# A change to a kernel

A Trainium2 kernel in Tile. Each change is traced through the code before it is run; then its result is given, and at the end why.

## The inputs

From the reference program:

~~~python
D_MODEL = 1024
BATCH = 1
SEQ = 1024
DEPTH = 1
HEAD_DIM = 64
ATTN_WIDTH = D_MODEL // 2
N_ATTN_HEADS = ATTN_WIDTH // HEAD_DIM
N_KV_HEADS = 2
GQA_GROUP = N_ATTN_HEADS // N_KV_HEADS
KV_WIDTH = N_KV_HEADS * HEAD_DIM
N_BRANCH = 3
MLP_WIDTH = D_MODEL - ATTN_WIDTH
MLP_GROUP_DIM = 64
N_MLP_GROUPS = MLP_WIDTH // MLP_GROUP_DIM
MIX_WIDTH = ATTN_WIDTH + MLP_WIDTH
IN_SIZES = (ATTN_WIDTH, KV_WIDTH, KV_WIDTH, KV_WIDTH, KV_WIDTH, KV_WIDTH, KV_WIDTH,
            N_BRANCH * N_ATTN_HEADS, MLP_WIDTH, MLP_WIDTH)
IN_WIDTH = sum(IN_SIZES)
CMP_LEN = 32
CMP_STRIDE = 16
CMP_HIDDEN = 256
SLC_LEN = 64
SLC_TOPK = 16
WINDOW = 512
QBLK = 64
CHUNK = 128
D_FF = -(-8 * D_MODEL // (3 * 256)) * 256
ALPHA = (2.0 * DEPTH) ** 0.25
BETA = (8.0 * DEPTH) ** -0.25
LN_EPS = 1e-5
NEG = -1e30
FORCED_SCORE = 1e6
kernel_name = "hymba_nsa_gmlp_deepnorm_adaln"
_first_inputs = setup_inputs
_narrow_inputs = setup_inputs
~~~

The reference program's inputs, by name, type and shape:

~~~text
x: float32 [1, 1024, 1024]
c: float32 [1, 1024]
w_ada: float32 [1, 1024, 6144]
b_ada: float32 [1, 6144]
w_in: float32 [1, 1024, 2328]
cmp_pos: float32 [1, 2, 32, 64]
cmp_w1: float32 [1, 2, 2048, 256]
cmp_w2: float32 [1, 2, 256, 64]
vn_g: float32 [1, 512]
vn_b: float32 [1, 512]
w_s: float32 [1, 8, 128, 128]
b_s: float32 [1, 8, 128]
out_g: float32 [1, 1024]
w_o: float32 [1, 1024, 1024]
ln1_g: float32 [1, 1024]
ln1_b: float32 [1, 1024]
w1: float32 [1, 1024, 2816]
w3: float32 [1, 1024, 2816]
w2: float32 [1, 2816, 1024]
ln2_g: float32 [1, 1024]
ln2_b: float32 [1, 1024]
~~~

## The kernel

This version passes the check below.

~~~python
from contextlib import ExitStack
import concourse.bass as bass
import concourse.tile as tile
from concourse import mybir
from concourse.masks import make_identity
from concourse._compat import with_exitstack
F32 = mybir.dt.float32
F32R = mybir.dt.float32r
AF = mybir.ActivationFunctionType
ALU = mybir.AluOpType
AX = mybir.AxisListType.X
PSUM = bass.MemoryType.PSUM
MULT, ADD, SUB = ALU.mult, ALU.add, ALU.subtract
S = 1024
D = 1024
NT = 8
NK = 8
NH = 8
FF = 2816
NF = FF // 128
ALPHA = 2.0 ** 0.25
EPS = 1e-5
BIG = 4.0e32
SLOPE = [2.0 ** -(h + 1) for h in range(NH)]
OFF = {"q": 0, "kc": 512, "vc": 640, "ksl": 768, "vsl": 896, "kwn": 1024, "vwn": 1152, "gt": 1280, "u": 1304, "v": 1816}
NOSYNC = mybir.DependencyInfo(mybir.DependencyClass.NoSync, mybir.DependencyReason.DATA)
NB, NR = 42, 4
PMAX, LEAD, TL = 10, 40.0, 1
WO = {(1, 0): 4}
UA, BG, PK, EW = 5, 0, (2, 2, 2, 0, 2, 0, 2, 2), "V"
def f(ap):
    return ap.bitcast(F32)
@with_exitstack
def hymba_kernel(ctx, tc, x, c, w_ada, b_ada, w_in, cmp_pos, cmp_w1, cmp_w2, vn_g, vn_b, w_s, b_s,
                 out_g, w_o, ln1_g, ln1_b, w1, w3, w2, ln2_g, ln2_b, out, dbg=None):
    nc = tc.nc
    x, out = x[0], out[0]
    w_ada, w_in, w_o, w1, w3, w2 = w_ada[0], w_in[0], w_o[0], w1[0], w3[0], w2[0]
    V_, P_, A_ = nc.vector, nc.gpsimd, nc.scalar
    dma = nc.sync.dma_start
    cst = ctx.enter_context(tc.tile_pool(name="cst", bufs=1))
    blk = ctx.enter_context(tc.tile_pool(name="blk", bufs=1))
    sml = ctx.enter_context(tc.tile_pool(name="sml", bufs=2))
    pss = ctx.enter_context(tc.tile_pool(name="pss", bufs=2, space=PSUM))
    psg = ctx.enter_context(tc.tile_pool(name="psg", bufs=4, space=PSUM))
    cnt, lasth, lastp = [0], [], []
    marks = []
    def nm_(p):
        cnt[0] += 1
        return f"{p}{cnt[0]}"
    def B(nm="b", dt=F32):
        return blk.tile([128, 1024], dt, tag="b", name=nm_(nm), bufs=NB)
    def RAW(nm="raw"):
        return blk.tile([128, 1024], F32, tag="raw", name=nm_(nm), bufs=NR)
    def H2(dt=F32, tag="h2"):
        return sml.tile([128, 512], dt, tag=tag, name=nm_(tag), bufs=4)
    def G(nm="g"):
        return psg.tile([128, 512], F32, tag="g", name=nm_(nm), bufs=3)
    def S2(nm="s"):
        return pss.tile([128, 2, 512], F32, tag="s", name=nm_(nm))
    def order(a, b):
        tc.add_manual_dep(a.ins, b.ins.name, NOSYNC, reason="order")
        return a
    def load(o, i, la=4):
        d = dma(o, i)
        if len(marks) >= la:
            order(d, marks[-la])
        return d
    def mm3(o, lh, rh, start, stop, mk=True):
        nc.tensor.matmul(o, lh[0], rh[0], start=start, stop=False)
        nc.tensor.matmul(o, lh[0], rh[1], start=False, stop=False)
        r = nc.tensor.matmul(o, lh[1], rh[0], start=False, stop=stop)
        if stop and mk:
            marks.append(r)
    def rnd(e, o, i):
        if e == "A":
            A_.activation(o, i, AF.Copy)
        elif e == "P":
            P_.tensor_scalar(o, i, 1.0, 0.0, MULT, ADD)
        else:
            V_.tensor_copy(o, i)
    def sub(o, i, h):
        return V_.tensor_tensor(o, i, f(h), SUB)
    def g64(ap):
        return ap.rearrange("p (g d) -> p g d", d=64)
    def bc64(ap, n):
        return ap.unsqueeze(2).to_broadcast([128, n, 64])
    ident = cst.tile([128, 128], F32, name="ident")
    make_identity(nc, ident)
    ones = cst.tile([128, 128], F32, name="ones")
    V_.memset(ones, 1.0)
    mhalf = cst.tile([128, 1], F32, name="mhalf")
    V_.memset(mhalf, -0.5)
    def rstd(o, v, n, scale):
        V_.tensor_scalar(o, v, scale, EPS, MULT, ADD)
        lastp[:] = [P_.tensor_tensor(o, o, mhalf.to_broadcast([128, n]), ALU.pow)]
    def trans4(p, src):
        for j in range(4):
            nc.tensor.transpose(out=p[:, j * 128:(j + 1) * 128], in_=src(j), identity=ident)
    seq = [None]
    def dseq(o, i):
        d = dma(o, i)
        if seq[0] is not None:
            order(d, seq[0])
        seq[0] = d
    rows = B("rows")
    dseq(rows[0:8, 0:128], c.rearrange("o (k p) -> (o k) p", p=128))
    pc = G("pc")
    nc.tensor.transpose(out=pc[:, 0:8], in_=rows[0:8, 0:128], identity=ident[0:8, 0:8])
    ccol = cst.tile([128, 8], F32, name="ccol")
    V_.tensor_copy(ccol, pc[:, 0:8])
    cact = cst.tile([128, 8], F32, name="cact")
    A_.activation(cact, ccol, AF.Tanh, scale=0.5)
    V_.scalar_tensor_tensor(cact, cact, 1.0, ccol, ADD, MULT)
    V_.tensor_scalar(cact, cact, 0.5, None, MULT)
    adat, xt = {}, []
    def load_ada(q, n):
        for k4 in range(0, NK, 4 // n):
            t = B("ada")
            tv = t.rearrange("p (k a n) -> p k a n", k=4 // n, a=2)
            for a in range(2):
                dseq(tv[:, :, a, :], w_ada[k4 * 128:(k4 + 4 // n) * 128, a * 1024 + q * 128:a * 1024 + (q + n) * 128]
                     .rearrange("(k p) n -> p k n", p=128))
            for k in range(4 // n):
                adat[q, k4 + k] = t[:, k * 256 * n:(k + 1) * 256 * n]
    def load_x(t):
        xb = B("x")
        dseq(xb, x[t * 128:(t + 1) * 128])
        xt.append(xb)
    def split(raw, eh="A", el="V"):
        h, l = B("wH", F32R), B("wL", F32R)
        rnd(eh, h, raw)
        if el == "P":
            P_.tensor_tensor(l, raw, f(h), SUB)
        else:
            sub(l, raw, h)
        return h, l
    wvr, wkr, wv, wkc = [], [], [], []
    def load_wv(k2):
        wvr.append(B("wvr"))
        dseq(wvr[k2].rearrange("p (k n) -> p k n", k=2),
             w_in[k2 * 256:(k2 + 1) * 256, OFF["v"]:OFF["v"] + 512].rearrange("(k p) n -> p k n", p=128))
    def load_wkc(k4):
        wkr.append(RAW("wkr"))
        dseq(wkr[k4].rearrange("p (k n) -> p k n", k=4),
             w_in[k4 * 512:(k4 + 1) * 512, OFF["kc"]:OFF["kc"] + 256].rearrange("(k p) n -> p k n", p=128))
    def split_start(q):
        if q % 2 == 0:
            h, l = split(wvr[q // 2], "A", EW)
            for i in range(2):
                wv.append((h[:, i * 512:(i + 1) * 512], l[:, i * 512:(i + 1) * 512]))
        if q % 4 == 0:
            h, l = split(wkr[q // 4], "A", EW)
            for i in range(4):
                wkc.append((h[:, i * 256:(i + 1) * 256], l[:, i * 256:(i + 1) * 256]))
    load_ada(0, 1)
    for t in range(4):
        load_x(t)
    dseq(rows[0:48, 128:256], b_ada.rearrange("o (k p) -> (o k) p", p=128))
    for i, v in enumerate((ln1_g, ln1_b, out_g)):
        dseq(rows[i * 8:8 + i * 8, 256:384], v.rearrange("o (k p) -> (o k) p", p=128))
    dseq(rows[24:32, 256:384], b_s[0])
    for i in range(2):
        dseq(rows[0:64, 384 + i * 64:448 + i * 64], cmp_pos[0].rearrange("a l d -> (a l) d"))
    load_wv(0)
    load_wkc(0)
    load_ada(1, 1)
    load_ada(2, 2)
    load_wv(1)
    load_ada(4, 2)
    load_wv(2)
    load_wkc(1)
    load_wv(3)
    load_ada(6, 1)
    load_ada(7, 1)
    for t in range(4, 8):
        load_x(t)
    cols = cst.tile([128, 80], F32, name="cols")
    pc = G("pc")
    nc.tensor.transpose(out=pc[:, 0:48], in_=rows[0:48, 128:256], identity=ident[0:48, 0:48])
    nc.tensor.transpose(out=pc[:, 48:80], in_=rows[0:32, 256:384], identity=ident[0:32, 0:32])
    nc.tensor.transpose(out=pc[:, 80:144], in_=rows[0:64, 384:512], identity=ident[0:64, 0:64])
    posT = cst.tile([128, 64], F32, name="posT")
    V_.tensor_copy(cols, pc[:, 0:80])
    V_.tensor_copy(posT, pc[:, 80:144])
    bcol, l1g, l1b, og, bs = cols[:, 0:48], cols[:, 48:56], cols[:, 56:64], cols[:, 64:72], cols[:, 72:80]
    mod = cst.tile([128, 4, 8], F32, name="mod")
    def ada_fma(acc, w, k, k0=0):
        if k == k0:
            V_.tensor_scalar(acc, w, cact[:, k:k + 1], None, MULT)
        else:
            V_.scalar_tensor_tensor(acc, w, cact[:, k:k + 1], acc, MULT, ADD)
    def ada_cols(acc, m, j0, c0, n):
        r = sml.tile([128, 2, n], F32, name="adr")
        p = [G("pm") for _ in range(n // 2)] or [G("pm")]
        for a in range(2):
            for i in range(n):
                z = a * n + i
                nc.tensor.transpose(out=p[z // 4][:, z % 4 * 128:(z % 4 + 1) * 128], in_=acc[:, a, i * 128:(i + 1) * 128], identity=ident)
        for z, pp in enumerate(p):
            w = min(2 * n, 4)
            V_.tensor_reduce(out=r.rearrange("p a i -> p (a i)")[:, z * 4:z * 4 + w],
                             in_=pp[:, 0:w * 128].rearrange("p (i q) -> p i q", q=128), op=ADD, axis=AX)
        for a in range(2):
            j = j0 + a
            V_.scalar_tensor_tensor(mod[:, m + a, c0:c0 + n], r[:, a, :], float(a), bcol[:, j * 8 + c0:j * 8 + c0 + n], ADD, ADD)
    def affine_split(p, sc, sh, h, l, e="V"):
        t = H2()
        A_.activation(h, p, AF.Identity, scale=sc, bias=sh)
        if e == "V":
            A_.activation(t, p, AF.Identity, scale=sc, bias=sh)
        else:
            V_.tensor_scalar(t, p, sc, sh, MULT, ADD)
        if e == "P":
            lasth[:] = [P_.tensor_tensor(l, t, f(h), SUB)]
        else:
            lasth[:] = [sub(l, t, h)]
    hH = [B("hH", F32R) for _ in range(NK)]
    hL = [B("hL", F32R) for _ in range(NK)]
    def make_t(k, hf):
        p = G("pt")
        trans4(p, lambda j: xt[hf * 4 + j][:, k * 128:(k + 1) * 128])
        return p
    def make_h(k, hf, p):
        cs = slice(hf * 512, hf * 512 + 512)
        affine_split(p, mod[:, 1, k:k + 1], mod[:, 0, k:k + 1], hH[k][:, cs], hL[k][:, cs], "P" if hf else "V")
    def OT(nm="ot"):
        return psg.tile([128, 512], F32, tag="ot", name=nm_(nm), bufs=1)
    def start_mm(k, hf, ts=range(4), kc=True):
        for t in ts:
            sl = slice(hf * 512 + t * 128, hf * 512 + (t + 1) * 128)
            mm3(acc4[t // 2][:, t % 2, :], (hH[k][:, sl], hL[k][:, sl]), wv[k], k == 0, k == NK - 1)
        for a in range(2 if kc else 0):
            wk = [w[:, a * 128:(a + 1) * 128] for w in wkc[k]]
            cs = slice(hf * 512, hf * 512 + 512)
            mm3(acck[a], wk, (hH[k][:, cs], hL[k][:, cs]), k == 0, k == NK - 1)
    def split_w_ws(src, views, small=False):
        raw = RAW()
        rv = raw.rearrange("p (k n) -> p k n", k=NK)
        for (s0, n, d0) in views:
            load(rv[:, :, d0:d0 + n], src[:, s0:s0 + n].rearrange("(k p) n -> p k n", p=128))
        if small:
            r = []
            for a in range(2):
                h, l = H2(F32R, "pt"), H2(F32R, "pt")
                rnd("A", h, raw[:, a * 512:(a + 1) * 512])
                sub(l, raw[:, a * 512:(a + 1) * 512], h)
                r += [(h[:, k * 128:(k + 1) * 128], l[:, k * 128:(k + 1) * 128]) for k in range(4)]
            return r
        h, l = split(raw)
        return [(h[:, k * 128:(k + 1) * 128], l[:, k * 128:(k + 1) * 128]) for k in range(NK)]
    def split_w_ts(src, views, n, per, la=4):
        res = []
        for k0 in range(0, NK, per):
            m = min(per, NK - k0)
            raw = RAW()
            for (s0, w, d0) in views:
                load(raw[:, :per * n].rearrange("p (k n) -> p k n", n=n)[:, :m, d0:d0 + w],
                     src[k0 * 128:(k0 + m) * 128, s0:s0 + w].rearrange("(k p) n -> p k n", p=128), la)
            h, l = B("wH", F32R), B("wL", F32R)
            rnd("A", h[:, :m * n], raw[:, :m * n])
            sub(l[:, :m * n], raw[:, :m * n], h[:, :m * n])
            for i in range(m):
                res.append((h[:, i * n:(i + 1) * n], l[:, i * n:(i + 1) * n]))
        return res
    def proj_ts(t, w, o):
        sl = slice(t * 128, (t + 1) * 128)
        for k in range(NK):
            mm3(o, (hH[k][:, sl], hL[k][:, sl]), w[k], k == 0, k == NK - 1)
    def proj_ws(w, hf, o):
        cs = slice(hf * 512, hf * 512 + 512)
        for k in range(NK):
            mm3(o, w[k], (hH[k][:, cs], hL[k][:, cs]), k == 0, k == NK - 1)
    acc4 = [S2("pv0") for i in range(2)]
    acck = [OT("pkc"), G("pvc")]
    prev = []
    for (q, n) in ((0, 1), (1, 1), (2, 2), (4, 2), (6, 1), (7, 1)):
        aq, ap_ = H2()[:, 0:n * 256], H2()[:, 0:n * 256]
        P_.tensor_scalar(ap_, adat[q, 0], cact[:, 0:1], 0.0, MULT, ADD)
        for k in range(1, PK[q]):
            tp = H2()[:, 0:n * 256]
            P_.tensor_scalar(tp, adat[q, k], cact[:, k:k + 1], 0.0, MULT, ADD)
            P_.tensor_tensor(ap_, ap_, tp, ADD)
        for k in range(PK[q], NK):
            ada_fma(aq, adat[q, k], k, PK[q])
        V_.tensor_tensor(aq, aq, ap_, ADD)
        pt = make_t(q, 0)
        if len(prev) == 2:
            start_mm(prev[0], 0)
        elif prev:
            start_mm(prev[0], 0, range(2), False)
        ada_cols(aq.rearrange("p (a n) -> p a n", a=2), 0, 0, q, n)
        make_h(q, 0, pt)
        if len(prev) == 2:
            start_mm(prev[1], 0)
        elif prev:
            start_mm(prev[0], 0, range(2, 4))
        split_start(q)
        if n == 2:
            make_h(q + 1, 0, make_t(q + 1, 0))
        prev = list(range(q, q + n))
    start_mm(7, 0)
    kT = [B("kT") for _ in range(2)]
    vn = [None] * 4
    def v_gelu(t, o):
        if t % 2 == 0:
            vn[t // 2] = B("vn")
        A_.activation(vn[t // 2][:, (t % 2) * 512:(t % 2) * 512 + 512], o, AF.Gelu_apprx_tanh)
    def norm_v(pairs):
        st = [sml.tile([128, 32], F32, name="st") for _ in pairs]
        for i, t2 in enumerate(pairs):
            a = yield
            order(V_.tensor_reduce(out=st[i][:, 0:16], in_=g64(vn[t2]), op=ADD, axis=AX), a)
            V_.tensor_scalar(st[i][:, 0:16], st[i][:, 0:16], 1.0 / 64, None, MULT)
            a = yield
            order(V_.tensor_tensor(g64(vn[t2]), g64(vn[t2]), bc64(st[i][:, 0:16], 16), SUB), a)
        for i, t2 in enumerate(pairs):
            sq = B("sq")
            A_.activation(sq, vn[t2], AF.Square)
            a = yield
            order(V_.tensor_reduce(out=st[i][:, 16:32], in_=g64(sq), op=ADD, axis=AX), a)
            rstd(st[i][:, 16:32], st[i][:, 16:32], 16, 1.0 / 64)
        for i, t2 in enumerate(pairs):
            gv, g2 = vn[t2], vn[t2].rearrange("p (n d) -> p n d", n=2)
            a = yield
            order(V_.tensor_tensor(g64(gv), g64(gv), bc64(st[i][:, 16:32], 16), MULT), a)
            a = yield
            order(V_.tensor_tensor(g2, g2, vng.unsqueeze(1).to_broadcast([128, 2, 512]), MULT), a)
            a = yield
            order(V_.tensor_tensor(g2, g2, vnb.unsqueeze(1).to_broadcast([128, 2, 512]), ADD), a)
    def advance(gen, after, n):
        for _ in range(n):
            try:
                gen.send(after)
            except StopIteration:
                return
    for hf in range(2):
        if hf:
            wu = split_w_ts(w_in, [(OFF["u"], 512, 0)], 512, 2, 5)
            acc4 = [S2("pv0") for i in range(2)]
            acck = [OT("pkc"), G("pvc")]
            pt = make_t(0, 1)
            for k in range(NK):
                make_h(k, 1, pt)
                if k < NK - 1:
                    pt = make_t(k + 1, 1)
                start_mm(k, 1)
        for a in range(2):
            rnd("VA"[a], kT[a][:, hf * 512:hf * 512 + 512], acck[a])
        for t in range(4):
            v_gelu(hf * 4 + t, acc4[t // 2][:, t % 2, :])
        if hf == 0:
            vngb = B("vngb")
            vng, vnb = vngb[:, 0:512], vngb[:, 512:1024]
            dma(vng, vn_g[0:1].to_broadcast([128, 512]))
            dma(vnb, vn_b[0:1].to_broadcast([128, 512]))
    ws_raw = B("ws")
    wsv = ws_raw.rearrange("p (g s) -> p g s", g=8)
    dma(wsv, w_s[0].rearrange("g t s -> t g s"))
    bgs = [[]]
    def bgstep(n=1):
        for _ in range(n):
            for q in bgs:
                if q:
                    q.pop(0)()
    def lazy(nm):
        c_ = []
        def get():
            if not c_:
                c_.append(B(nm))
            return c_[0]
        return get
    def ada_tiles(src, acc, bias=None):
        def one(k):
            t = RAW("ada")
            for a in range(2):
                load(t[:, a * 512:(a + 1) * 512], src(k, a), 3)
            if k == 0 and bias is not None:
                P_.memset(acc(), 0.0)
                load(acc()[0:1], bias, 3)
                V_.scalar_tensor_tensor(acc(), t, cact[:, 0:1], acc(), MULT, ADD)
            else:
                ada_fma(acc(), t, k)
        for k in range(NK):
            bgs[0].append(lambda k=k: one(k))
        for _ in range(3):
            bgs[0].append(lambda: None)
    rowt = {}
    def ada_row(j, nm):
        acc = lazy("acc")
        ada_tiles(lambda k, a: w_ada[k * 128:(k + 1) * 128, j * 1024 + a * 512:j * 1024 + (a + 1) * 512], acc,
                  b_ada[0:1, j * 1024:(j + 1) * 1024])
        def fin():
            o = rowt[nm] = B(nm)
            for hf in range(2):
                p = G("pr")
                nc.tensor.matmul(p, ones, acc()[:, hf * 512:hf * 512 + 512], start=True, stop=True)
                V_.tensor_scalar(o[:, hf * 512:hf * 512 + 512], p, 1.0, None, ADD)
        bgs[0].append(fin)
    ada_row(2, "g1r")
    for hf in range(2):
        acc_ = lazy("acc")
        ada_tiles(lambda k, a, hf=hf: w_ada[k * 128:(k + 1) * 128, (3 + a) * 1024 + hf * 512:(3 + a) * 1024 + (hf + 1) * 512], acc_)
        bgs[0].append(lambda hf=hf, acc_=acc_: ada_cols(acc_().rearrange("p (a n) -> p a n", a=2), 2, 3, hf * 4, 4))
    A2 = cst.tile([128, 8], F32, name="A2")
    B2 = cst.tile([128, 8], F32, name="B2")
    def fin_ab():
        V_.tensor_tensor(A2, l1g, mod[:, 3, :], MULT)
        V_.tensor_tensor(B2, l1b, mod[:, 3, :], MULT)
        V_.tensor_tensor(B2, B2, mod[:, 2, :], ADD)
    bgs[0].append(fin_ab)
    kcH = cst.tile([128, 2, 64], F32R, name="kcH")
    kcL = cst.tile([128, 2, 64], F32R, name="kcL")
    vcm = [cst.tile([128, 128], F32R, name=f"vcm{i}") for i in range(2)]
    cmps = {}
    def cmp_blk(a, q):
        bb = cmps[a, q] = B("blk")
        bv = bb.rearrange("p (l v n) -> p l v n", l=8, v=2)
        V_.memset(bv[:, :, :, 63:64], 0.0)
        for lp in range(2):
            for kv in range(2):
                base = kT[a][kv * 64:kv * 64 + 64, q * 16 + lp:q * 16 + lp + 1]
                iv = bass.AP(tensor=base.tensor, offset=base.offset, ap=[list(base.ap[0]), [2, 8], [16, 63]])
                pv = posT[kv * 64:kv * 64 + 64, a * 32 + q * 16 + lp:a * 32 + q * 16 + lp + 15:2].unsqueeze(2).to_broadcast([64, 8, 63])
                o = bv[lp * 64:lp * 64 + 64, :, kv, 0:63]
                (V_ if kv or lp else P_).tensor_tensor(o, iv, pv, ADD)
    def cmp_mm(a, q, l4):
        if q == 0 and l4 == 0:
            cmps[a] = OT("hid")
        raw = RAW()
        r0 = (q * 8 + l4) * 128
        load(raw.rearrange("p (l n) -> p l n", l=4), cmp_w1[0, a, r0:r0 + 512].rearrange("(l p) n -> p l n", p=128))
        for l in range(4):
            nc.tensor.matmul(cmps[a][:, 0:256], cmps[a, q][:, (l4 + l) * 128:(l4 + l + 1) * 128], raw[:, l * 256:(l + 1) * 256],
                             start=q == 0 and l4 + l == 0, stop=q == 1 and l4 + l == 7)
    def cmp_fin(a):
        cb = B("cb")
        hs, hT = cb[:, 0:256], cb[:, 256:512].rearrange("p (a n) -> p a n", a=2)
        w2a = cb[:, 512:640].rearrange("p (a d) -> p a d", a=2)
        w2d = cb[:, 640:896].rearrange("p (a z d) -> p a z d", a=2, z=2)
        load(w2a, cmp_w2[0, a].rearrange("(i p) d -> p i d", p=128))
        A_.activation(hs, cmps[a][:, 0:256], AF.Gelu_apprx_tanh)
        yield
        p = G("ph")
        for i in range(2):
            nc.tensor.transpose(out=p[:, i * 128:(i + 1) * 128], in_=hs[:, i * 128:(i + 1) * 128], identity=ident)
        V_.tensor_copy(cb[:, 256:512], p[:, 0:256])
        yield
        p = G("pk2")
        if a == 0:
            for i in range(2):
                V_.tensor_copy(w2d[:, :, i, :], w2a)
            for i in range(2):
                nc.tensor.matmul(p[:, 0:128], w2d[:, i].rearrange("p z d -> p (z d)"), hT[:, i, :], start=(i == 0), stop=(i == 1))
            kf = kcH.rearrange("p v n -> p (v n)")
            rnd("A", kf, p[:, 0:128])
            sub(kcL.rearrange("p v n -> p (v n)"), p[:, 0:128], kf)
        else:
            for i in range(2):
                nc.tensor.matmul(p[:, 0:64], hT[:, i, :], w2a[:, i, :], start=(i == 0), stop=(i == 1))
            for kv in range(2):
                src = p[kv * 64:kv * 64 + 64, 0:64]
                for z in range(2):
                    rnd("A", vcm[kv][z * 64:z * 64 + 64, 0:64], src)
                v0 = vcm[kv][kv * 64:kv * 64 + 64]
                for z in range(2):
                    sub(vcm[kv][z * 64:z * 64 + 64, 64:128], src, v0[:, 0:64])
    ym, ymb = [], []
    def proj_u(t):
        if t % 2 == 0:
            yb = B("ym")
            ymb.append(yb)
            ym.extend([yb[:, 0:512], yb[:, 512:1024]])
        o = G("pu")
        proj_ts(t, wu, o)
        A_.activation(ym[t], o, AF.Gelu_apprx_tanh)
    for a in range(2):
        for q in range(2):
            cmp_blk(a, q)
    proj_u(0)
    proj_u(1)
    bgstep(BG)
    P_.affine_select(out=wsv, in_=wsv, pattern=[[0, 8], [-1, 128]], compare_op=ALU.is_ge, fill=0.0, base=0, channel_multiplier=1)
    wsT = B("wsT")
    for a in range(2):
        p = G("pws")
        trans4(p, lambda j: ws_raw[:, (a * 4 + j) * 128:(a * 4 + j + 1) * 128])
        rnd("A", wsT[:, a * 512:a * 512 + 512], p)
    nv = norm_v((0, 1))
    next(nv)
    advance(nv, lasth[0], 12)
    fins = [cmp_fin(a) for a in range(2)]
    for a in range(2):
        for q in range(2):
            for l4 in (0, 4):
                cmp_mm(a, q, l4)
        next(fins[a])
        proj_u(2 + a)
        bgstep(BG)
        next(fins[a])
    proj_u(4)
    bgstep(BG)
    for a in range(2):
        next(fins[a], None)
    def gating(t2):
        vv = vn[t2].rearrange("p (n g d) -> p n g d", n=2, d=64)
        for g in range(0, 8, 4):
            o = G("psv")
            for gg in range(4):
                nc.tensor.matmul(o[:, gg * 128:(gg + 1) * 128], wsT[:, (g + gg) * 128:(g + gg + 1) * 128], vv[:, :, g + gg, :],
                                 start=True, stop=True)
            for gg in range(4):
                yv = ymb[t2].rearrange("p (n g d) -> p n g d", n=2, d=64)[:, :, g + gg, :]
                lasth[:] = [V_.scalar_tensor_tensor(yv, o[:, gg * 128:(gg + 1) * 128].rearrange("p (n d) -> p n d", d=64),
                                        bs[:, g + gg:g + gg + 1], yv, ADD, MULT)]
    wvg = split_w_ts(w_in, [(OFF["vsl"], 128, 0), (OFF["vwn"], 152, 128)], 280, 3)
    for t in range(UA, NT):
        proj_u(t)
        bgstep()
        if t >= 6:
            gating(t - 6)
    def rms(y, n):
        st = sml.tile([128, 16], F32, name="st8")[:, 0:n]
        sq = (H2() if n == 8 else B("sq"))[:, 0:n * 64]
        A_.activation(sq, y, AF.Square)
        V_.tensor_reduce(out=st, in_=g64(sq), op=ADD, axis=AX)
        rstd(st, st, n, 1.0 / 64)
        P_.tensor_tensor(g64(y), g64(y), bc64(st, n), MULT)
    def q_weights(pr):
        return split_w_ws(w_in, [(pr * 64, 64, 0), (pr * 64 + 256, 64, 64)], pr % 2 == 1)
    V = []
    gate = cst.tile([128, 8, 24], F32, name="gate")
    for t in range(NT):
        if t % 2 == 0:
            vb = B("V", F32R)
            V += [vb[:, 0:512], vb[:, 512:1024]]
        if t == 3:
            wks = split_w_ws(w_in, [(OFF["ksl"], 128, 0)])
            wkw = split_w_ws(w_in, [(OFF["kwn"], 128, 0)])
        o = G("pvg")
        proj_ts(t, wvg, o[:, 0:280])
        vv = V[t].rearrange("p (b z d) -> p b z d", b=4, z=2)
        ov = o[:, 0:256].rearrange("p (b d) -> p b d", d=64)
        rnd("A", vv[:, :, 0, :], ov)
        r = sub(vv[:, :, 1, :], ov, vv[:, :, 0, :])
        A_.activation(gate[:, t, :], o[:, 256:280], AF.Tanh, scale=0.5)
        bgstep()
        if t == 0:
            nv = norm_v((2, 3))
            next(nv)
        advance(nv, r, 2)
        if t == 7:
            gating(2)
    gv2 = gate.rearrange("p t g -> p (t g)")
    V_.tensor_scalar(gv2, gv2, 0.5, 0.5, MULT, ADD)
    g0 = gate[:, 0, :].rearrange("p (h b) -> p h b", b=3)[:, :, 0]
    P_.affine_select(out=g0, in_=g0, pattern=[[0, 8]], compare_op=ALU.is_ge, fill=0.0, base=-31, channel_multiplier=1)
    KHb = {(br, hf): B("KH", F32R) for br in range(2) for hf in range(2)}
    KLb = {hf: B("KL", F32R) for hf in range(2)}
    KH = lambda br, kv, hf: KHb[br, hf][:, kv * 512:(kv + 1) * 512]
    KL = lambda br, hf: KLb[hf][:, br * 512:(br + 1) * 512]
    for br in range(2):
        if br:
            wq = q_weights(0)
        for hf in range(2):
            o = G("pk")
            proj_ws(wkw if br else wks, hf, o)
            for kv in range(2):
                ps = slice(kv * 64, kv * 64 + 64)
                po = slice(64 - kv * 64, 128 - kv * 64)
                kh = KH(br, kv, hf)
                rnd("A", kh[ps], o[ps])
                sub(KL(br, hf)[ps], o[ps], kh[ps])
                rnd("A" if kv else "V", kh[po], o[ps])
            bgstep(2)
            if br == 0 and hf == 0:
                gating(3)
            rms(ymb[br * 2 + hf], 16)
    Qb = {(kv, hf, p): B("Q", F32R) for kv in range(2) for hf in range(2) for p in range(2)}
    Q = lambda h, hf: Qb[h // 4, hf, h % 4 // 2][:, (h % 2) * 512:(h % 2) * 512 + 512]
    for pr in range(4):
        wn = q_weights(pr + 1) if pr < 3 else None
        for hf in range(2):
            o = G("pq")
            proj_ws(wq, hf, o)
            for a in range(2):
                h = pr + 4 * a
                sc = 0.125 / SLOPE[h]
                ps = slice(a * 64, a * 64 + 64)
                po = slice(64 - a * 64, 128 - a * 64)
                qt = Q(h, hf)
                A_.activation(qt[ps], o[ps], AF.Copy, scale=sc)
                V_.scalar_tensor_tensor(qt[po], o[ps], sc, f(qt[ps]), MULT, SUB)
            bgstep()
        wq = wn
    bgstep(100)
    distm, dwc = B("distm"), B("dwc")
    distw, distc = dwc[:, 0:640], dwc[:, 640:760]
    order(P_.iota(distm, pattern=[[1, 1024]], base=-896, channel_multiplier=-1, allow_small_or_imprecise_dtypes=True), marks[-2])
    P_.affine_select(out=distm, in_=distm, pattern=[[-1, 1024]], compare_op=ALU.is_ge, fill=-BIG, base=896, channel_multiplier=1)
    P_.affine_select(out=distw, in_=distm[:, 384:1024], pattern=[[1, 640]], compare_op=ALU.is_ge, fill=-BIG, base=-1,
                     channel_multiplier=-1)
    order(P_.iota(distc, pattern=[[16, 120]], base=31 - 896, channel_multiplier=-1, allow_small_or_imprecise_dtypes=True), marks[-2])
    P_.affine_select(out=distc, in_=distc, pattern=[[-16, 120]], compare_op=ALU.is_ge, fill=-BIG, base=896 - 31, channel_multiplier=1)
    def softmax(P, ps, master, slope, nm, den):
        V_.tensor_tensor_reduce(out=P, in0=ps, in1=master, scale=-slope, scalar=3.0e38, op0=ADD, op1=ALU.min, accum_out=nm)
        A_.activation(P, P, AF.Exp, scale=-1.0, bias=nm, accum_out=den)
    ORDER = list(range(NT - 1, -1, -1))
    units = [(i, kv, br) for i in ORDER for kv in range(2) for br in (0, 2, 1)]
    Y = [None] * NT
    ots, stt, PP = {}, {}, {}
    def span(u):
        i, kv, br = u
        if br == 0:
            return 0, 64
        return (0 if br == 1 else max(0, i - 4) * 128), (i + 1) * 128
    def gcol(i, h, br):
        return gate[:, i, h * 3 + br:h * 3 + br + 1]
    def stage_a(u, hh):
        i, kv, br = u
        hf = i // 4
        qs = slice((i % 4) * 128, (i % 4) * 128 + 128)
        lo, hi = span(u)
        if hh == 0:
            stt[u] = sml.tile([128, 3, 4], F32, name="ast", bufs=6)
        st = stt[u]
        ps = S2("ps").rearrange("p a n -> p (a n)")
        if br == 0:
            Pc = PP[u, 0] = sml.tile([128, 4, 64], F32, name="Pc", bufs=2)
            for hh in range(4):
                o = ps[:, hh * 256:hh * 256 + 256]
                ql = Q(kv * 4 + hh, hf)[:, qs]
                nc.tensor.matmul(o, ql, kcH[:, kv:kv + 1, :].to_broadcast([128, 4, 64]), start=True, stop=False)
                nc.tensor.matmul(o, ql, kcL[:, kv:kv + 1, :].to_broadcast([128, 4, 64]), start=False, stop=True)
            for hh in range(4):
                softmax(Pc[:, hh, :], ps[:, hh * 256:hh * 256 + 64], distc[:, 56 - 8 * i:120 - 8 * i], SLOPE[kv * 4 + hh],
                        st[:, 0, hh:hh + 1], st[:, 1, hh:hh + 1])
            V_.reciprocal(st[:, 2, :], st[:, 1, :])
            for hh in range(4):
                P_.tensor_scalar(Pc[:, hh, :], Pc[:, hh, :], st[:, 2, hh:hh + 1], gcol(i, kv * 4 + hh, 0), MULT, MULT)
            return
        h = kv * 4 + hh
        kq = slice(kv * 64, kv * 64 + 64)
        W = hi - lo
        for kf in range(2):
            a, b = max(lo, kf * 512), min(hi, kf * 512 + 512)
            if a >= b:
                continue
            if b - a < 256:
                if a == kf * 512:
                    b = a + 256
                else:
                    a = b - 256
            ks = slice(a - kf * 512, b - kf * 512)
            nc.tensor.matmul(ps[:, a:b], Q(h, hf)[:, qs], KH(br - 1, kv, kf)[:, ks], start=True, stop=False)
            nc.tensor.matmul(ps[:, a:b], Q(h, hf)[kq, qs], KL(br - 1, kf)[kq, ks], start=False, stop=True)
        if i >= 4:
            P = B("P")[:, 0:W]
        else:
            if hh % 2 == 0:
                PP[u, "b"] = B("P")
            P = PP[u, "b"][:, (hh % 2) * 512:(hh % 2) * 512 + W]
        PP[u, hh] = P
        m = distm[:, 1024 - W:1024] if br == 1 else distw[:, 640 - W:640]
        softmax(P, ps[:, lo:hi], m, SLOPE[h], st[:, 0, hh:hh + 1], st[:, 1, hh:hh + 1])
        V_.reciprocal(st[:, 2, hh:hh + 1], st[:, 1, hh:hh + 1])
        P_.tensor_scalar(P, P, st[:, 2, hh:hh + 1], gcol(i, h, br), MULT, MULT)
    def stage_t(u, j):
        i, kv, br = u
        lo, hi = span(u)
        pt = G("pt")
        ph = H2(F32R, "pt")
        if br == 0:
            for hh in range(4):
                nc.tensor.transpose(out=pt[0:64, hh * 128:(hh + 1) * 128], in_=PP[u, 0][:, hh, :], identity=ident)
            rnd("A", ph[0:64], pt[0:64])
            sub(ph[64:128], pt[0:64], ph[0:64])
            return ph, None
        trans4(pt, lambda hh: PP[u, hh][:, j * 128 - lo:(j + 1) * 128 - lo])
        pl = H2(F32R, "pt")
        rnd("A", ph, pt)
        sub(pl, pt, ph)
        return ph, pl
    def stage_v(u, j, hl):
        i, kv, br = u
        if br == 0:
            ots[i, kv] = OT()
            nc.tensor.matmul(ots[i, kv], vcm[kv], hl[0], start=True, stop=False)
            return
        ot = ots[i, kv]
        vs = V[j][:, ((br - 1) * 2 + kv) * 128:((br - 1) * 2 + kv + 1) * 128]
        last = br == 1 and j == i
        nc.tensor.matmul(ot, vs, hl[0], start=False, stop=False)
        r = nc.tensor.matmul(ot, vs, hl[1], start=False, stop=last)
        if last:
            marks.append(r)
            ots[i, kv] = H2()
            A_.activation(ots[i, kv], ot, AF.Copy)
    def stage_e(i, kv):
        po = G("po")
        trans4(po, lambda hh: ots[i, kv][:, hh * 128:(hh + 1) * 128])
        if Y[i] is None:
            yb = B("y")
            Y[i - i % 2], Y[i - i % 2 + 1] = yb[:, 0:512], yb[:, 512:1024]
        V_.tensor_reduce(out=Y[i][:, kv * 256:kv * 256 + 256].rearrange("p (h d) -> p h d", d=64),
                         in_=po.rearrange("p (h z d) -> p h d z", z=2, d=64), op=ADD, axis=AX)
        if kv == 1:
            rms(Y[i], 8)
    asteps, csteps = [], []
    for n, u in enumerate(units):
        lo, hi = span(u)
        w = 2.0 if u[2] == 0 else (hi - lo) / 128.0
        asteps += [(n, u, hh, w) for hh in range(1 if u[2] == 0 else 4)]
        csteps += [(n, u, j) for j in ([0] if u[2] == 0 else range(lo // 128, hi // 128))]
    na, adone, cdone, live = 0, 0.0, 0.0, 0.0
    tq, eq = [], []
    wo = []
    wor = []
    def load_wo():
        k = len(wor)
        wor.append(RAW("wor"))
        load(wor[k], w_o[k * 128:(k + 1) * 128], 3)
    NC_ = len(csteps)
    for n in range(NC_ + TL):
        if n < NC_:
            un, u, j = csteps[n]
            if u[2] == 0 and (u[0], u[1]) in WO:
                for k in range(WO[u[0], u[1]]):
                    load_wo()
            while na < len(asteps):
                an, au, hh, w = asteps[na]
                if an > un and (live >= PMAX or adone - cdone >= LEAD):
                    break
                stage_a(au, hh)
                adone += w
                live += (au[2] != 0) * (1.0 if au[0] >= 4 else 0.5)
                na += 1
            tq.append((u, j, stage_t(u, j)))
        if n >= TL:
            u, j, hl = tq.pop(0)
            stage_v(u, j, hl)
            cdone += 2.0 if u[2] == 0 else 4.0
            if u[2] and (j + 1) * 128 == span(u)[1]:
                live -= 4.0 if u[0] >= 4 else 2.0
                if u[2] == 1:
                    eq.append((n + 2, u[0], u[1]))
        while eq and (n >= eq[0][0] or n == NC_ + TL - 1):
            _, i, kv = eq.pop(0)
            stage_e(i, kv)
    ada_row(5, "g2r")
    def ln_stats(r):
        st6 = sml.tile([128, 2, 6], F32, name="st6")
        mv = sml.tile([128, 4], F32, name="mv")
        for a in range(2):
            V_.bn_stats(st6[:, a, :], r[:, a * 512:a * 512 + 512])
        V_.bn_aggr(mv[:, 0:2], st6)
        rstd(mv[:, 2:3], mv[:, 1:2], 1, 1.0)
        return mv
    def make_y(t):
        yH, yL = B("yH", F32R), B("yL", F32R)
        for a in range(2):
            p = G("py")
            trans4(p, lambda j: (ym[t] if a else Y[t])[:, j * 128:(j + 1) * 128])
            sl = slice(a * 512, a * 512 + 512)
            rnd("A", yH[:, sl], p)
            sub(yL[:, sl], p, yH[:, sl])
        return yH, yL
    R = Z = [None] * NT
    h2H, h2L = {}, {}
    def make_h2(hf):
        for k in range(NK):
            if k % 2 == 0:
                b1, b2 = B("h2H", F32R), B("h2L", F32R)
            cs = slice((k % 2) * 512, (k % 2) * 512 + 512)
            h2H[hf, k], h2L[hf, k] = b1[:, cs], b2[:, cs]
            p = G("pz")
            trans4(p, lambda j: Z[hf * 4 + j][:, k * 128:(k + 1) * 128])
            affine_split(p, A2[:, k:k + 1], B2[:, k:k + 1], h2H[hf, k], h2L[hf, k], "VW"[k % 2])
            yield
    def residual(hf):
        for r in Z[hf * 4:hf * 4 + 4]:
            order(P_.tensor_tensor(r, r, lag, MULT), lastp[0])
            P_.tensor_tensor(r, r, lab, ADD)
    def advance_h2(n=1):
        for _ in range(n):
            if h2gen:
                next(h2gen[0], None)
    def split_wo(k):
        if k >= len(wor):
            load_wo()
        h, l = B("woH", F32R), B("woL", F32R)
        A_.activation(h, wor[k], AF.Copy, scale=og[:, k:k + 1])
        V_.scalar_tensor_tensor(l, wor[k], og[:, k:k + 1], f(h), MULT, SUB)
        wo.append((h, l))
    h2gen = []
    groups = [(ORDER[0:2], [1] * 8)] + [([t], [8]) for t in ORDER[2:6]] + [(ORDER[6:8], [2, 2, 1, 1, 1, 1])]
    split_wo(0)
    ynext = [make_y(t) for t in groups[0][0]]
    for k in range(1, NK):
        split_wo(k)
    for n_, (ts, chunks) in enumerate(groups):
        ys, os_ = ynext, []
        for t in ts:
            Z[t] = B("z")
            load(Z[t], x[t * 128:(t + 1) * 128])
            os_.append(S2("pwo"))
        k0 = 0
        for kn in chunks:
            for (yH, yL), o in zip(ys, os_):
                for hf in range(2):
                    cs = slice(hf * 512, hf * 512 + 512)
                    for k in range(k0, k0 + kn):
                        ks = slice(k * 128, k * 128 + 128)
                        mm3(o[:, hf, :], (yH[:, ks], yL[:, ks]), (wo[k][0][:, cs], wo[k][1][:, cs]), k == 0, k == NK - 1)
                    if kn > 1:
                        advance_h2()
            k0 += kn
        if n_ < len(groups) - 1:
            ynext = [make_y(t) for t in groups[n_ + 1][0]]
        bgstep(4)
        for t, o in zip(ts, os_):
            z = Z[t]
            for a in range(2):
                hs = slice(a * 512, a * 512 + 512)
                v = H2()
                V_.tensor_tensor(v, o[:, a, :], rowt["g1r"][:, hs], MULT)
                V_.scalar_tensor_tensor(z[:, hs], z[:, hs], ALPHA, v, MULT, ADD)
            mv = ln_stats(z)
            V_.tensor_scalar(z, z, mv[:, 0:1], mv[:, 2:3], SUB, MULT)
        if t == 4:
            h2gen.append(make_h2(1))
    advance_h2(100)
    h2gen[:] = [make_h2(0)]
    def load_up(src, f0):
        ra = []
        for a in range(2):
            raw = RAW()
            ra.append(raw)
            load(raw.rearrange("p (k n) -> p k n", k=4),
                 src[a * 512:(a + 1) * 512, f0 * 128:(f0 + 2) * 128].rearrange("(k p) n -> p k n", p=128))
        return ra
    def split_up(ra, ff):
        h, l = B("wH", F32R), B("wL", F32R)
        for a in range(2):
            iv = ra[a].rearrange("p (k n) -> p k n", k=4)[:, :, ff * 128:(ff + 1) * 128]
            hv = h[:, a * 512:a * 512 + 512].rearrange("p (k n) -> p k n", k=4)
            lv = l[:, a * 512:a * 512 + 512].rearrange("p (k n) -> p k n", k=4)
            rnd("A", hv, iv)
            sub(lv, iv, hv)
        return h, l
    def up(w13, hf, aH, aL):
        cs = slice(hf * 512, hf * 512 + 512)
        o = []
        for w in w13:
            p = G("pf")
            for k in range(NK):
                ws = slice(k * 128, k * 128 + 128)
                mm3(p, (w[0][:, ws], w[1][:, ws]), (h2H[hf, k], h2L[hf, k]), k == 0, k == NK - 1)
                if k % 4 == 3 and H2S:
                    advance_h2(H2S.pop(0))
            o.append(p)
        s = H2()
        A_.activation(s, o[0], AF.Silu)
        V_.tensor_tensor(s, s, o[1], MULT)
        rnd("A", aH[:, cs], s)
        sub(aL[:, cs], s, aH[:, cs])
    def finish(z, t):
        V_.tensor_tensor(z, z, l2g, MULT)
        P_.tensor_tensor(z, z, l2b, ADD)
        dma(out[t * 128:(t + 1) * 128], z)
    H2S = [0, 0, 1, 1, 1, 1, 2, 2]
    sizes = [2] * 9 + [4]
    f0 = 0
    for g, nf in enumerate(sizes):
        acts, w2s, ws = [], [], []
        for ff in range(nf):
            if ff % 2 == 0:
                r1, r3 = load_up(w1, f0 + ff), load_up(w3, f0 + ff)
            ws.append((split_up(r1, ff % 2), split_up(r3, ff % 2)))
            acts.append((B("aH", F32R), B("aL", F32R)))
            for hf in (1, 0) if g else (1,):
                up(ws[ff], hf, *acts[ff])
        if g == 0:
            advance_h2(100)
            lag = B("lag")
            load(lag, ln1_g[0:1].to_broadcast([128, 1024]))
            P_.tensor_scalar(lag, lag, ALPHA, 0.0, MULT, ADD)
            lab = B("lab")
            load(lab, ln1_b[0:1].to_broadcast([128, 1024]))
            P_.tensor_scalar(lab, lab, ALPHA, 0.0, MULT, ADD)
            residual(0)
            residual(1)
            for ff in range(nf):
                up(ws[ff], 0, *acts[ff])
        for ff in range(nf):
            raw = RAW("w2r")
            r0 = (f0 + ff) * 128
            load(raw, w2[r0:r0 + 128])
            V_.tensor_tensor(raw, raw, rowt["g2r"], MULT)
            w2s.append(split(raw))
        f0 += nf
        fin = g == len(sizes) - 1
        if fin:
            l2g, l2b = B("l2g"), B("l2b")
            load(l2g, ln2_g[0:1].to_broadcast([128, 1024]), 2)
            load(l2b, ln2_b[0:1].to_broadcast([128, 1024]), 2)
        def down(o, t, hf, ff):
            ts_ = slice(t * 128, t * 128 + 128)
            cs = slice(hf * 512, hf * 512 + 512)
            mm3(o[:, hf, :], [a[:, ts_] for a in acts[ff]], [w[:, cs] for w in w2s[ff]], ff == 0, ff == nf - 1)
        for t in range(NT):
            if t % 2 == 0:
                os_ = [S2("pd"), S2("pd")]
                if t == 0:
                    for ff in range(nf):
                        for tt in range(2):
                            for hf in range(2):
                                down(os_[tt], tt, hf, ff)
            o = os_[t % 2]
            if t >= 2:
                for hf in range(2):
                    for ff in range(nf):
                        down(o, t, hf, ff)
            if not fin:
                V_.tensor_tensor(R[t], R[t], o.rearrange("p a n -> p (a n)"), ADD)
                continue
            st6 = sml.tile([128, 2, 6], F32, name="st6")
            mv = sml.tile([128, 4], F32, name="mv")
            hs = [slice(a * 512, a * 512 + 512) for a in range(2)]
            for a in range(2):
                V_.tensor_tensor(R[t][:, hs[a]], R[t][:, hs[a]], o[:, a, :], ADD)
                V_.bn_stats(st6[:, a, :], R[t][:, hs[a]])
            V_.bn_aggr(mv[:, 0:2], st6)
            rstd(mv[:, 2:3], mv[:, 1:2], 1, 1.0)
            z = B("zo")
            if t < NT - 2:
                P_.tensor_scalar(mv[:, 3:4], mv[:, 0:1], mv[:, 2:3], -1.0, MULT, MULT)
                A_.activation(z, R[t], AF.Identity, scale=mv[:, 2:3], bias=mv[:, 3:4])
                if t:
                    finish(*late)
                late = (z, t)
                continue
            if t == NT - 2:
                finish(*late)
            for a in range(2):
                V_.scalar_tensor_tensor(z[:, hs[a]], R[t][:, hs[a]], mv[:, 0:1], l2g[:, hs[a]], SUB, MULT)
            for a in range(2):
                V_.scalar_tensor_tensor(z[:, hs[a]], z[:, hs[a]], mv[:, 2:3], l2b[:, hs[a]], MULT, ADD)
                dma(out[t * 128:(t + 1) * 128, hs[a]], z[:, hs[a]])
_INS = ["x", "c", "w_ada", "b_ada", "w_in", "cmp_pos", "cmp_w1", "cmp_w2", "vn_g", "vn_b", "w_s", "b_s",
        "out_g", "w_o", "ln1_g", "ln1_b", "w1", "w3", "w2", "ln2_g", "ln2_b"]
def kernel(**inputs):
    import numpy as _np
    import concourse.bacc as _bacc
    from concourse.bass_utils import run_bass_kernel_spmd as _run
    nc = _bacc.Bacc("TRN2", target_bir_lowering=False, num_devices=1)
    arrays, args = {}, []
    for name in _INS:
        a = _np.ascontiguousarray(inputs[name])
        arrays[f"in_{name}"] = a
        args.append(nc.dram_tensor(f"in_{name}", a.shape, mybir.dt.from_np(a.dtype), kind="ExternalInput").ap())
    o = nc.dram_tensor("out_0", (1, S, D), F32, kind="ExternalOutput").ap()
    with tile.TileContext(nc, schedule_with_timeline_sim=True) as tc:
        hymba_kernel(tc, *args, o)
    r = _run(nc, [arrays], core_ids=[0])
    return r.results[0]["out_0"]
~~~

## The check

Each version is built for the chip and then run in the instruction-level simulator with its race detector on. The run must end, and the outputs must be finite and agree with the reference within bounds. A version can fail by a data race, a semaphore race, a deadlock, NaN or inf, wrong values, a read of memory that it has not written, or a refusal by the build. The simulator fills memory that was never written with NaN and refuses most reads of bytes that still belong to an earlier tile. Tile gives a tile its slot at its first write; tiles of one tag take their slots in the order in which the code first writes them, while other ready work may be reordered; a deadlock over slots is found when the kernel is built. The race detector takes semaphore waits and drains, with what follows from them, as order. Queue order serves between TensorE's matmuls and transposes, except in the row-tile case below; on another engine it does not order a compute instruction's write after an earlier compute instruction's read, whatever the distance. It also counts as data races, when nothing orders them, two engines on one PSUM bank and 32-partition quadrant, reads included; two matmuls from different row tiles of one tiling mode into one bank and quadrant; and two Pool instructions in which different Q7 cores both read or both write the same 16 partitions, the cores being counted from each operand's start partition. A wait on an engine's compute instruction covers its earlier compute instructions. Most reads of SBUF or PSUM bytes last written under another tensor's name are refused, padding included.

## Change 1, to the kernel above

~~~diff
--- before.py
+++ after.py
@@ -24,7 +24,7 @@
 SLOPE = [2.0 ** -(h + 1) for h in range(NH)]
 OFF = {"q": 0, "kc": 512, "vc": 640, "ksl": 768, "vsl": 896, "kwn": 1024, "vwn": 1152, "gt": 1280, "u": 1304, "v": 1816}
 NOSYNC = mybir.DependencyInfo(mybir.DependencyClass.NoSync, mybir.DependencyReason.DATA)
-NB, NR = 42, 4
+NB, NR = 43, 3
 PMAX, LEAD, TL = 10, 40.0, 1
 WO = {(1, 0): 4}
 UA, BG, PK, EW = 5, 0, (2, 2, 2, 0, 2, 0, 2, 2), "V"
~~~

### Trace

1. There is one hunk. `NB, NR = 42, 4` becomes `NB, NR = 43, 3`. Tag `b` of pool `blk` goes from 42 to 43 slots and tag `raw` from 4 to 3. No shape, PSUM bank or explicit semaphore is altered. Every caller of `RAW()` and `B()` now rotates over a different number of slots.

2. Space. Both tags hold `[128, 1024]` tiles of 4-byte elements, 4096 bytes per partition. One slot is added and one is removed, so the SBUF total does not change. This closes on arithmetic.

3. Tag `b` with one more slot. More slots only relax waits on releases, and no tile is indexed by slot number. Nothing is lost here.

4. Tag `raw`, first users. `load_wkc(0)` and `load_wkc(1)` take two slots, which `split_start(0)` and the later `split_start(4)` read. At most two are live. `split_w_ts` and `split_w_ws` each take one `RAW`, load it, and split it in the same pass; their readers need no later raw tile. `ada_tiles.one(k)` reads its tile at once through `ada_fma` or `scalar_tensor_tensor`. `cmp_mm` reads its tile in four matmuls at once. In all of these a tile's last reader does not depend on a later raw tile, so three slots only slow the prefetch.

5. `WO = {(1, 0): 4}` preloads four `wor` tiles during attention. Could the fourth block for ever? `wor[0..2]` fill three slots. `wor[3]` waits for the readers of `wor[0]`, which are the `A_.activation(h, wor[k], ...)` and the `scalar_tensor_tensor` of `split_wo(0)`. Those need `og`, `wor[0]` and two `b` slots, whose earlier holders are attention tiles that do not depend on `wor[3]`. No raw tile of another kind is written between, because `bgstep(100)` emptied the queue and `ada_row(5, ...)` is appended only after attention. Then `split_wo(0)` frees a slot, `wor[3]` lands, and `split_wo(3)` reads it. The stretch is late but finite.

6. The up projections. For `ff % 2 == 0` the code runs `r1, r3 = load_up(w1, f0 + ff), load_up(w3, f0 + ff)`. Each `load_up` makes two raws, so the write order is r1[0], r1[1], r3[0], r3[1]: four tiles against three slots. When can the first be released? Each raw holds two column blocks, `src[..., f0 * 128:(f0 + 2) * 128]`, and `split_up(ra, ff)` reads only block `ff`. The last readers of r1[0] are therefore the `rnd` and `sub` of `split_up(r1, 1)`, in the next trip of the `ff` loop. The same holds for r1[1], and r3[0] waits for `split_up(r3, 1)`. None of the three held slots can go free before trip ff=1.

7. Can trip ff=1 be scheduled before r3[1] lands? Its `split_up(r1, 1)` needs only r1[0] and r1[1], which are loaded, so reordering might rescue it. Its outputs, however, are `B("wH")` and `B("wL")` of tag `b`, and first writes within a tag follow code order. The `b` first writes at g=0 are: `wH`, `wL` of `split_up(r1, 0)`; `wH`, `wL` of `split_up(r3, 0)`; then `aH`, `aL` of `acts[0]`, written in `up(ws[0], 1, ...)`; only then the pair of `split_up(r1, 1)`.

8. Do the earlier members of that list need r3[1]? The `wH` and `wL` of `split_up(r3, 0)` are first written at a=0 from r3[0], so they get their slots. `aH` is first written by `rnd("A", aH[:, cs], s)`. There `s` comes from `V_.tensor_tensor(s, s, o[1], MULT)`, and `o[1]` sums all `NK = 8` matmuls over `w13[1]`. Its k=4..7 columns are the a=1 half of r3's split, so they read r3[1].

9. The cycle is: r3[1]'s load waits for a raw slot; the soonest release is r1[0] or r1[1] after `split_up(r1, 1)`; that waits for its `b` turn behind `aH`; `aH` waits for `o[1]`, hence for r3[1]. The extra `b` slot does not help, because the turn, not the slot count, blocks. With four raw slots all the loads land and the cycle is absent.

10. Remaining places. `w2r` tiles in `V_.tensor_tensor(raw, raw, rowt["g2r"], MULT)` are split immediately and close. The last group with `nf = 4` repeats the cycle of step 9 twice.

11. Weighing. The raw shortage in `load_up` is certain under the slot rules and does not depend on timing; the `wor` shortage only delays. No data is touched wrongly before it. The forecast is a slot deadlock, found while the kernel is being built, at group g=0 of the feed-forward.

Verdict before the run: it deadlocks (chance of passing: 4 in 100).

### Result

The version deadlocked.

~~~text
DeadlockException: Deadlock detected!
Tile raw1157_6302 (needed by I-6303, InstDMACopy from kernel.py::65) is waiting for a slot of tag 'raw' of pool 'blk' (bufs=3); all of that tag's slots are held by raw1154_6296, raw1155_6298, raw1156_6300.
If the tiles on a line above must be live at the same time, raise bufs= for their tag or give some of them another tag.
  line 963, in kernel: with tile.TileContext(nc, schedule_with_timeline_sim=True) as tc:
~~~

## Trying a fix

Steps 6 to 9 found it. Four consecutive numbers fit only the paired `load_up` calls: `raw1154`, `raw1155` and `raw1156` are r1[0], r1[1] and r3[0], and `raw1157` is r3[1], refused under `NR` = 3. A repair must make every raw's last reader precede the fourth write.

~~~diff
--- before.py
+++ after.py
@@ -833,20 +833,8 @@
     h2gen[:] = [make_h2(0)]
     def load_up(src, f0):
-        ra = []
-        for a in range(2):
-            raw = RAW()
-            ra.append(raw)
-            load(raw.rearrange("p (k n) -> p k n", k=4),
-                 src[a * 512:(a + 1) * 512, f0 * 128:(f0 + 2) * 128].rearrange("(k p) n -> p k n", p=128))
-        return ra
-    def split_up(ra, ff):
-        h, l = B("wH", F32R), B("wL", F32R)
-        for a in range(2):
-            iv = ra[a].rearrange("p (k n) -> p k n", k=4)[:, :, ff * 128:(ff + 1) * 128]
-            hv = h[:, a * 512:a * 512 + 512].rearrange("p (k n) -> p k n", k=4)
-            lv = l[:, a * 512:a * 512 + 512].rearrange("p (k n) -> p k n", k=4)
-            rnd("A", hv, iv)
-            sub(lv, iv, hv)
-        return h, l
+        raw = RAW()
+        load(raw.rearrange("p (k n) -> p k n", k=NK),
+             src[:, f0 * 128:(f0 + 1) * 128].rearrange("(k p) n -> p k n", p=128))
+        return raw
     def up(w13, hf, aH, aL):
         cs = slice(hf * 512, hf * 512 + 512)
@@ -875,7 +863,6 @@
         acts, w2s, ws = [], [], []
         for ff in range(nf):
-            if ff % 2 == 0:
-                r1, r3 = load_up(w1, f0 + ff), load_up(w3, f0 + ff)
-            ws.append((split_up(r1, ff % 2), split_up(r3, ff % 2)))
+            r1, r3 = load_up(w1, f0 + ff), load_up(w3, f0 + ff)
+            ws.append((split(r1), split(r3)))
             acts.append((B("aH", F32R), B("aL", F32R)))
             for hf in (1, 0) if g else (1,):
~~~

Each trip now writes two raws, each holding all eight k blocks of one `ff`, and both are split before another raw is written, so three slots suffice. `split` gives the same column layout and the same order of `b` tiles; the slot counts stay 43 and 3. The `wor` preload precedes the refused tile and evidently got its slots. The remaining risk is an unforeseen conflict in the new schedule or a second fault after group 0, which looks small. Chance of passing: 92 in 100.

The patched version passed the check.

The pass confirms that three `raw` slots suffice once each tile is split whole; `NB, NR = 43, 3` stays. The patch cures the fault. Two phrases go too far. "fit only" fails: `cmp_mm` also names four consecutive raws, though its matmuls exclude suffixes two apart. "must make every raw's last reader precede" fails as a rule on code order: in the code `wor[0]` is read after the load of `wor[3]`, and that passed, because that read does not depend on `wor[3]`. A chip run was not made.

## Why change 1 failed

The deciding rule is the check's statement that tiles of one tag are first written in code order; the message's `bufs=3` supplies the count. A slot shortage becomes a cycle when the first release waits, through another tag's order, on the tile without a slot. `NR` at 4 protected these lines, since all four loads land. The message does not name the group; the first is likely.

On a chip. The build stops while the instructions are being ordered, so no program exists and nothing reaches a chip.

The trace in hindsight. Steps 6 to 9 decided it.

Step 7 is false in its list, "`wH`, `wL` of `split_up(r3, 0)`; then `aH`, `aL`". `H2S` starts 0, 0, 1, 1, so the first `up` advances `make_h2(0)` twice, and one `h2H`, `h2L` pair is first written before `aH`. The cycle stands regardless. Step 8 miscounts: `o[1]` sums eight `mm3` calls of three matmuls each, 24 matmuls; its dependence on r3[1] is right.

Step 10 names only the last group; by the code every group has the cycle, though the build stopped before showing more than one. The result fits step 5's claim that the `wor` tiles only delay, and the patched version, which leaves `WO` alone, passes with three slots.

To carry over. When a change lowers a tag's slot count, count the tiles loaded together before any is last read, and check whether the first release waits, through another tag's first-write order, on the tile that lacks a slot.
